# A change to a kernel

A Trainium2 kernel in Tile. Each change is traced through the code before it is run; then its result is given, and at the end why.

## The inputs

From the reference program:

~~~python
D_MODEL = 1024
BATCH = 1
SEQ = 256
DEPTH = 2
N_EVEN = (DEPTH + 1) // 2
N_ODD = DEPTH // 2
A_WIDTH = D_MODEL // 2
A_HEADS = 4
A_HEAD_DIM = A_WIDTH // A_HEADS
MLSTM_CHUNK = 128
CONV_WIDTH = 5
B_WIDTH = D_MODEL - A_WIDTH
B_GROUPS = 4
B_GROUP_DIM = B_WIDTH // B_GROUPS
SGU_CHUNK = 128
AB_IN = 4 * A_WIDTH + 4 * A_HEADS + 2 * B_WIDTH
C_HEADS = 16
C_NOPE = 64
C_ROPE = 32
C_V = 64
Q_LORA = 384
KV_LORA = 256
C_IN = Q_LORA + KV_LORA + C_ROPE
ROPE_BASE = 10000.0
Q_BLOCK = 128
D_FF = 4 * D_MODEL
EPS = 1e-6
DEPTH_2 = 1
N_HEADS = 16
HEAD_DIM = D_MODEL // N_HEADS
N_MIXERS = 2
CHUNK = 64
LEFT_CHUNKS = 8
BAND = (LEFT_CHUNKS + 1) * CHUNK
REL_CLIP = 128
N_REL = (CHUNK - 1) + REL_CLIP + 1
D_FF_2 = int(math.ceil(D_MODEL * 8 / 3 / 256) * 256)
N_A_LAYERS = (DEPTH_2 + N_MIXERS - 1) // N_MIXERS
RMS_EPS = 1e-6
_drawn_inputs = setup_inputs
def setup_inputs(seed=0):
    out = dict(first_inputs(seed))
    for name, value in second_inputs(seed + 1).items():
        if name != "x":
            out[name + "_2"] = value
    return out
def setup_inputs(seed=0):
    import zlib
    import numpy as np
    out = dict(_drawn_inputs(seed))
    spreads = {}
    factors = {'ab_norm': 2.903,
     'ab_head_g': 7.141,
     'ab_v_g': 7.022,
     'ab_bs': 7.614,
     'c_norm': 8.0,
     'c_q_g': 8.0,
     'c_kv_g': 8.0,
     'g_pre_mix_2': 3.263,
     'g_post_mix_2': 3.514,
     'g_pre_ffn_2': 3.67,
     'g_post_ffn_2': 4.847}
    for name, (base, spread) in spreads.items():
        noise = np.random.default_rng([zlib.crc32(name.encode()), seed]).standard_normal(out[name].shape)
        drawn = base * np.exp(spread * noise) if base else spread * noise
        out[name] = __import__('jax').numpy.asarray(drawn.astype(out[name].dtype))
    for name, factor in factors.items():
        out[name] = (out[name] * factor).astype(out[name].dtype)
    return out
~~~

## The kernel

This version passes the check below. Parts that the changes do not touch are left out, as marked.

~~~python
import math
from contextlib import ExitStack, nullcontext
import numpy as np
import concourse.bass as bass
import concourse.tile as tile
from concourse import mybir
from concourse._compat import with_exitstack
F32 = mybir.dt.float32
F32R = mybir.dt.float32r
BF16 = mybir.dt.bfloat16
I32 = mybir.dt.int32
AF = mybir.ActivationFunctionType
ALU = mybir.AluOpType
AX = mybir.AxisListType.X
P = 128
T = 256
D = 1024
KB = D // P
# ... lines 19 to 27 left out
_COLS = {}
# ... lines 29 to 35 left out
    _COLS[_name] = (_n, _w)
    _n += _w
NCOLS = _n
_TWO_PI = 2.0 * math.pi
def spread(ap, axis, n):
    shape = list(ap.shape)
    shape[axis] = n
    return ap.broadcast_to(shape)
# ... lines 44 to 57 left out
class Later:
# ... lines 59 to 64 left out
    def tick(self, dt):
        self.now += dt
        while self.q and self.q[0][0] <= self.now:
            self.q.pop(0)[2]()
# ... lines 69 to 71 left out
class Stream:
    RAW = 3
    BUFS = 4
    def __init__(self, tc, later, raw_pool, hl_pool, items, on_pool=()):
        nc = tc.nc
        self.tc, self.behind = tc, None
        self.on_pool = set(on_pool)
        self.nc, self.later, self.raw_pool, self.hl_pool, self.items = nc, later, raw_pool, hl_pool, items
# ... lines 80 to 96 left out
    def split(self):
        i = self.n_split
        if i >= len(self.items):
            return
        self.n_split += 1
        w = self.items[i].shape[-1]
# ... lines 103 to 107 left out
        parts = [slice(j * w // n, (j + 1) * w // n) for j in range(n)]
        eng = self.nc.gpsimd if i in self.on_pool else self.nc.vector
        def h(s):
            with self.tc.issue_after(self.behind.ins) if self.behind else nullcontext():
                self.nc.scalar.activation(hi[:, s], r[:, s], AF.Copy)
        def l(s, last):
            eng.tensor_tensor(lo[:, s], r[:, s], hi[:, s].bitcast(F32), op=ALU.subtract)
# ... lines 115 to 117 left out
        for n, s in enumerate(parts):
            steps.append(lambda s=s: h(s))
            steps.append(lambda s=s, last=n == len(parts) - 1: l(s, last))
# ... lines 121 to 132 left out
    def get(self):
        i = self.n_use
        self.n_plan = max(self.n_plan, i + 1)
        self.force(i)
        self.n_use += 1
        return self.hl.pop(i)
    def done(self, held=1, t=0.3):
        while self.n_plan < min(self.n_use + self.BUFS - held, len(self.items)):
            i = self.n_plan
            self.n_plan += 1
            for _ in range(2 * self.parts(i)):
                self.later(t, lambda i=i: self.step(i))
                t += 2.2 / self.parts(i)
@with_exitstack
def block_kernel(ctx, tc, a, out):
# ... lines 148 to 150 left out
    keep = ctx.enter_context(tc.tile_pool(name="keep", bufs=1))
    rawp = ctx.enter_context(tc.tile_pool(name="rawp", bufs=Stream.RAW))
    hlp = ctx.enter_context(tc.tile_pool(name="hlp", bufs=Stream.BUFS))
    tmp = ctx.enter_context(tc.tile_pool(name="tmp", bufs=2))
    mm = ctx.enter_context(tc.tile_pool(name="mm", bufs=4, space=bass.MemoryType.PSUM))
    aux = ctx.enter_context(tc.tile_pool(name="aux", bufs=4, space=bass.MemoryType.PSUM))
    dram = ctx.enter_context(tc.tile_pool(name="dram", bufs=1, space=bass.MemoryType.DRAM))
# ... lines 158 to 162 left out
    def auxt():
        return aux.tile([P, 512], F32, tag="aux", name="aux")
    head = keep.tile([P, NCOLS + KB * T], F32, name="head")
    cols = head[:, 0:NCOLS]
    x = head[:, NCOLS:].rearrange("p (k t) -> p k t", k=KB)
    xh = keep.tile([P, KB, T], F32R, name="xh")
# ... lines 169 to 184 stand in the diff
    def load_x(k0, k1):
        c = slice(NCOLS + k0 * T if k0 else 0, NCOLS + k1 * T)
        nc.sync.dma_start(head[:, c], a["head"][:, c])
    parts = {0: (0, 1), 1: (1, 2), 2: (2, 4), 4: (4, 6), 6: (6, 8)}
    for i in range(2):
        S.dma(parts=4, between=lambda j, i=i: load_x(*parts[4 * i + j]) if 4 * i + j in parts else None)
    S.dma()
    ident = keep.tile([P, P], F32, name="ident")
# ... lines 193 to 198 left out
    ps = auxt()
    for _ in range(WARM):
        pe.matmul(ps[:, 0:P], ones, ones, start=True, stop=True)
    warm = keep.tile([P, 1], F32, name="warm")
    act.activation(warm, ones[:, 0:1], AF.Exp)
    def sel(t, src, fill, base, cm, step, cmp):
# ... lines 205 to 210 stand in the diff
    r_col = [keep.tile([P, 2], F32, name=f"r_col{i}") for i in range(2)]
    rbc = [keep.tile([P, T], F32, name=f"rbc{i}") for i in range(2)]
    s_acc = [keep.tile([P, T], F32, name=f"s_acc{i}") for i in range(2)]
    def per_k(t, n=KB):
        return [t[:, k] for k in range(n)]
    XH, XL = per_k(xh), per_k(xl)
    state = {}
    def split_x(k, src, scale):
        act.activation(xh[:, k], src, AF.Copy, scale=scale)
        dve.scalar_tensor_tensor(xl[:, k], src, scale, xh[:, k].bitcast(F32), op0=ALU.mult,
                                 op1=ALU.subtract)
    def split_lo(k, g):
        dve.scalar_tensor_tensor(xl[:, k], x[:, k], col(g, k), xh[:, k].bitcast(F32), op0=ALU.mult,
                                 op1=ALU.subtract)
    def stat(k, src, acc, last=KB - 1, scale=1.0):
        if k == 0:
            act.activation(acc, src, AF.Square, scale=scale)
        else:
            sq = tmp.tile([P, T], F32, tag="sq", name="sq", bufs=3)
            act.activation(sq, src, AF.Square, scale=scale)
            state["sum"] = (dve if k == last else pool).tensor_tensor(acc, acc, sq, op=ALU.add)
    def colsum(acc):
        ps = auxt()
        for tt in range(2):
            pe.matmul(ps[:, tt:tt + 1], acc[:, tt * P:(tt + 1) * P], ones[:, 0:1], start=True, stop=True)
        return ps[:, 0:2]
    def rsq(dst, ps, inv_n, eps=EPS):
        v = tmp.tile([P, 2], F32, tag="v2", name="v2")
        dve.tensor_scalar(v, ps, inv_n, eps, op0=ALU.mult, op1=ALU.add)
        pool.tensor_tensor(dst, v, nhalf[:, 0:2], op=ALU.pow)
    def diag(c2, scale=None):
        dg = tmp.tile([P, 2, 2, P], F32R, tag="dg", name="dg", bufs=2)
        for tt in range(2):
            c, h = c2[:, tt:tt + 1], dg[:, 0, tt]
            if scale is not None:
                cs = tmp.tile([P, 1], F32, tag="cs", name="cs")
                dve.tensor_scalar(cs, c, scale, None, op0=ALU.mult)
                c = cs
            dve.tensor_scalar(h, ident, c, None, op0=ALU.mult)
            dve.scalar_tensor_tensor(dg[:, 1, tt], ident, c, h.bitcast(F32), op0=ALU.mult, op1=ALU.subtract)
        return dg
    def spread_rows(dst, dg):
        ps = auxt()
        for i in range(2):
            pe.matmul(ps[:, 0:T], ones_r, dg[:, i].rearrange("p a b -> p (a b)"), start=i == 0, stop=i == 1)
        S.behind = act.activation(dst, ps[:, 0:T], AF.Copy)
    def bcast(dst, c2, scale=None, dt=0.0):
        dg = diag(c2, scale)
        if dt:
# ... lines 260 to 265 stand in the diff
        pe.matmul(ps, wl, h, start=False, stop=stop)
        later.tick(0.33)
    def tgemm(h, l, nk, nm, evac, group=2, bpc=BLK, lead=0, ks=None, pre=None, psums={}):
        m = 0
        if lead:
            nch = lead * nk // BLK
            chs = [S.get() for _ in range(nch)]
            pss = [None] * lead
            ks = ks or list(range(nk))
            for j, k in enumerate(ks):
                if pre and j in pre:
                    pre[j]()
                for i in range(lead):
# ... lines 279 to 281 left out
                    wh, wl = chs[c]
                    s = slice(b * P, (b + 1) * P)
                    three(pss[i][:, 0:T], wh[:, s], wl[:, s], h[k], l[k], j == 0, j == nk - 1)
            for i in range(lead):
                evac(i, pss[i][:, 0:T].rearrange("p (a b) -> p a b", a=1))
            S.done()
            m = lead
        b = 0
        wh = wl = None
        while m < nm:
            g = min(group, nm - m)
            ps = psums.get(m, mmt)().rearrange("p (a b) -> p a b", a=2)
            for i in range(g):
                for k in range(nk):
                    if b == bpc:
                        S.done()
                        b = 0
                    if b == 0:
                        wh, wl = S.get()
                    s = slice(b * P, (b + 1) * P)
                    three(ps[:, i], wh[:, s], wl[:, s], h[k], l[k], k == 0, k == nk - 1)
                    b += 1
            evac(m, ps[:, 0:g])
            if b == bpc:
                S.done()
                b = 0
            m += g
        if b:
            S.done()
    def mgemm(h, l, nk, evac, per=4, psum=None, apart=False):
        pss = [(psum or mmt)() for _ in range(2)]
        n = nk // per
        def part(tt, k, w):
            wh, wl = w
            s = slice(k % per * 512, (k % per + 1) * 512)
            ts = slice(tt * P, (tt + 1) * P)
            pe.matmul(pss[tt], h[k][:, ts], wh[:, s], start=k == 0, stop=False)
            pe.matmul(pss[tt], h[k][:, ts], wl[:, s], start=False, stop=False)
            pe.matmul(pss[tt], l[k][:, ts], wh[:, s], start=False, stop=k == nk - 1)
            later.tick(0.65)
        if apart:
            ws = [S.get() for _ in range(n)]
            S.done(held=n, t=T0)
            for tt in range(2):
                for k in range(nk):
                    part(tt, k, ws[k // per])
                evac(tt, pss[tt])
        else:
            for c in range(n):
                w = S.get()
# ... lines 332 to 334 left out
                if c < n - 1:
                    S.done()
# ... lines 337 to 339 left out
    def tgemm_tok(h, l, nk, evac, psum, pre={}):
        pss = [[psum() for _ in range(2)] for _ in range(2)]
        def part(tt, n, k, w):
            wh, wl = w
            ts, ns = slice(tt * P, (tt + 1) * P), slice((k % 2 * 2 + n) * 512, (k % 2 * 2 + n + 1) * 512)
            ps = pss[tt][n]
            pe.matmul(ps, h[k][:, ts], wh[:, ns], start=k == 0, stop=False)
            pe.matmul(ps, h[k][:, ts], wl[:, ns], start=False, stop=False)
            pe.matmul(ps, l[k][:, ts], wh[:, ns], start=False, stop=k == nk - 1)
            later.tick(0.65)
        step = 0
        for k in range(nk - 4):
            if k % 2 == 0:
                w = S.get()
# ... lines 354 to 359 left out
            if k % 2:
                S.done()
        ws = [S.get(), S.get()]
        S.done(held=2)
        for tt in range(2):
            for n in range(2):
                for k in range(nk - 4, nk):
                    part(tt, n, k, ws[(k - nk + 4) // 2])
                evac(tt, n, pss[tt][n])
    def residual(m, ps, acc, g):
        for i in range(ps.shape[1]):
            k = m + i
            dve.tensor_tensor(x[:, k], ps[:, i], x[:, k], op=ALU.add)
            stat(k, x[:, k], acc)
            split_x(k, x[:, k], col(g, k))
    def residual_scaled(m, ps, acc, g, rb):
        for i in range(ps.shape[1]):
            k = m + i
            t = tmp.tile([P, T], F32, tag="rs", name="rs")
            dve.tensor_tensor(t, ps[:, i], rb, op=ALU.mult)
            dve.tensor_tensor(x[:, k], t, x[:, k], op=ALU.add)
            stat(k, x[:, k], acc)
            split_x(k, x[:, k], col(g, k))
    def ffn(acc_in, acc_out, g_next, extra=None, side=None):
        with tc.tile_pool(name="ffn", bufs=1) as fp:
            hh = fp.tile([P, 32, T], F32R, name="hh")
            hl = fp.tile([P, 32, T], F32R, name="hl")
            def evac(m, ps):
                g = ps.shape[1]
# ... lines 389 to 394 left out
            def chain():
                rsq(r_col[0], colsum(acc_in), 1.0 / D)
# ... lines 397 to 401 left out
            tgemm(XH, XL, KB, 32, evac, lead=4)
            tgemm(per_k(hh, 32), per_k(hl, 32), 32, 8,
                  lambda m, ps: (residual_scaled(m, ps, acc_out, g_next, rbc[0]) if extra is None
                                 else extra(m, ps, rbc[0])), group=1)
    with tc.tile_pool(name="ab", bufs=1) as ap:
        trU = ap.tile([P, P], F32, name="trU")
        trL = ap.tile([P, P], F32, name="trL")
        flip = ap.tile([P, P], F32, name="flip")
        sel(flip, ones, 0.0, -(P - 1), 1, 1, ALU.is_equal)
        sel(trU, ones, 0.0, 0, -1, 1, ALU.is_ge)
# ... lines 412 to 417 stand in the diff
        ybh = ap.tile([P, 4, T], F32R, name="ybh")
        ybl = ap.tile([P, 4, T], F32R, name="ybl")
        qk = ap.tile([P, 8, T], F32, name="qk")
        vx = ap.tile([P, 2, 4, P + 1], F32, name="vx")
        E = ap.tile([P, 8, 3, P], F32, tag="E", name="E")
        uT = ap.tile([P, 4, T], F32, name="uT")
# ... lines 424 to 435 left out
        S.split()
        S.split()
        for k in range(KB):
            g = col("ab_norm", k)
            if k % 2:
                act.activation(xh[:, k], x[:, k], AF.Copy, scale=g)
            else:
                dve.tensor_scalar(xh[:, k], x[:, k], g, None, op0=ALU.mult)
            split_lo(k, "ab_norm")
            S.step(k // 4)
# ... lines 446 to 472 stand in the diff
            act.activation(e1, G[:, :, 8:16], AF.Abs)
            act.activation(e1, e1, AF.Exp, scale=-1.0)
            S.behind = act.activation(e1, e1, AF.Ln, bias=1.0)
            dve.scalar_tensor_tensor(lf, G[:, :, 8:16], 0.0, e1, op0=ALU.min, op1=ALU.subtract)
        def gates_cumsum():
            pb = auxt()
# ... lines 479 to 487 left out
        def gates_scan():
            pa = auxt()
            pb = auxt()
            aF = state["MF"] = ap.tile([8, T], F32, tag="aF", name="aF")
            for tt in range(2):
                ts = slice(tt * P, (tt + 1) * P)
                pe.matmul(pa[0:8, ts], a_t[:, tt], ident, start=True, stop=True)
                pe.matmul(pb[0:8, ts], a_t[:, 1 - tt], flip, start=True, stop=True)
            dve.tensor_copy(aF, pa[0:8, 0:T])
            dve.tensor_copy(aB, pb[0:8, 0:T])
            dve.tensor_tensor_scan(aF, aF, aF, 0.0, op0=ALU.max, op1=ALU.max)
            dve.tensor_tensor_scan(aB, aB, aB, 0.0, op0=ALU.max, op1=ALU.max)
        def gates_tok():
            pm = auxt()
            for tt in range(2):
                ts = slice(tt * P, (tt + 1) * P)
                pe.matmul(pm[:, tt * 4:tt * 4 + 4], state["MF"][:, ts], ident[0:8, 0:4], start=True, stop=True)
                pe.matmul(pm[:, 12 - tt * 4:16 - tt * 4], aB[:, ts], ident[0:8, 4:8], start=True, stop=True)
            dve.tensor_copy(M_t[:, :, 0:4], pm[:, 0:8].rearrange("p (a b) -> p a b", a=2))
            dve.tensor_copy(Mp, pm[:, 8:16].rearrange("p (a b) -> p a b", a=2))
        def gates_flip():
            pm = auxt()
            pe.matmul(pm[:, 0:8], flip, Mp.rearrange("p a b -> p (a b)"), start=True, stop=True)
            dve.tensor_copy(M_t[:, :, 4:8], pm[:, 0:8].rearrange("p (a b) -> p a b", a=2))
            dve.tensor_tensor(ebm, state["bb"], M_t, op=ALU.add)
            act.activation(ebm, ebm, AF.Exp, scale=-1.0)
        def gates_rows():
            pm = auxt()
            for tt in range(2):
                pe.matmul(pm[0:8, tt * P:(tt + 1) * P], M_t[:, tt], ident, start=True, stop=True)
            hi = ap.tile([8, T], F32R, tag="aF", name="MRh")
# ... lines 519 to 522 left out
        def gates_E(hd):
            pm = auxt().rearrange("p (a b) -> p a b", a=2)
            for i in range(2):
                for j in range(2):
                    pe.matmul(pm[:, i], spread(id8[:, hd + i:hd + i + 1], 1, P), state["MR"][j], start=j == 0,
# ... lines 528 to 542 left out
        cpool = ctx_c = tc.tile_pool(name="cv", bufs=2)
        cv = cpool.__enter__()
# ... lines 545 to 567 left out
        with tc.tile_pool(name="mix", bufs=2) as mp:
# ... lines 569 to 670 left out
            mctx.__enter__()
            tgemm(XH, XL, KB, 4, qk_evac)
            tgemm(XH, XL, KB, 4, lambda m, ps: qk_evac(4 + m, ps))
# ... lines 674 to 679 left out
            mgemm(XH, XL, KB, vb_evac)
            mctx.__exit__(None, None, None)
# ... lines 682 to 684 left out
            tgemm(XH, XL, KB, 4, u_evac)
# ... lines 686 to 693 left out
            tgemm(XH, XL, KB, 4, oa_evac)
            for h in range(2, 4):
                later((2.0, 2.7)[h - 2], lambda h=h: ha(h))
            tgemm(YH, YL, KB, 8, lambda m, ps: residual(m, ps, s_acc[1], "ffn_norm0"), lead=4,
                  ks=[4, 5, 6, 7, 0, 1, 2, 3])
        cpool.__exit__(None, None, None)
    rope_ctx = tc.tile_pool(name="rope", bufs=1)
    rope = rope_ctx.__enter__()
    cosT = rope.tile([P, T], F32, name="cosT")
    sinT = rope.tile([P, T], F32, name="sinT")
    def rope_tables(fp):
# ... lines 705 to 712 left out
        dve.tensor_scalar(nf, ang, 1.0 / _TWO_PI, MAGIC, op0=ALU.mult, op1=ALU.add)
        dve.tensor_scalar(nf, nf, MAGIC, None, op0=ALU.subtract)
        dve.tensor_scalar(nh, nf, 1.0 / 2048, MAGIC, op0=ALU.mult, op1=ALU.add)
        dve.tensor_scalar(nh, nh, MAGIC, 2048.0, op0=ALU.subtract, op1=ALU.mult)
        dve.tensor_tensor(nf, nf, nh, op=ALU.subtract)
        for c in PI_PARTS:
            for n_ in (nh, nf):
                dve.scalar_tensor_tensor(ang, n_, -c, ang, op0=ALU.mult, op1=ALU.add)
        dve.tensor_scalar(ang, ang, PI_SAFE, -PI_SAFE, op0=ALU.min, op1=ALU.max)
        act.activation(nf, ang, AF.Abs)
        dve.tensor_scalar(nf, nf, -1.0, math.pi / 2, op0=ALU.mult, op1=ALU.add)
# ... lines 724 to 727 left out
    ffn(s_acc[1], s_acc[0], "c_norm", side=(30.0, rope_tables))
    with tc.tile_pool(name="mla", bufs=1) as ap:
        mpc = tc.tile_pool(name="mlt", bufs=2)
        mp = mpc.__enter__()
        ckv = mp.tile([P, 2, T], F32, tag="ckv", name="ckv", bufs=1)
# ... lines 733 to 736 left out
        v = ap.tile([P, 2, D], F32, name="v")
        yh = ap.tile([P, KB, T], F32R, name="yh")
        yl = ap.tile([P, KB, T], F32R, name="yl")
        r2 = ap.tile([P, 2], F32, name="r2")
        rq = ap.tile([P, 2], F32, name="rq")
        rkv = ap.tile([P, 2], F32, name="rkv")
# ... lines 743 to 748 stand in the diff
                          start=True, stop=True)
        def lat_rms(dst, key, n):
            c_stat(key)
            t = mp.tile([P, 2], F32, tag="lr", name="lr")
            dve.tensor_tensor(t, pst[key][:, 0:2], r2, op=ALU.mult)
            dve.tensor_scalar(t, t, 1.0 / n, EPS, op0=ALU.mult, op1=ALU.add)
# ... lines 755 to 764 left out
        def kv_split():
            for j in range(2):
                dve.tensor_tensor(ckv[:, j], ckv[:, j], rbc[1], op=ALU.mult)
                act.activation(ch[:, j], ckv[:, j], AF.Copy)
                dve.tensor_tensor(cl[:, j], ckv[:, j], ch[:, j].bitcast(F32), op=ALU.subtract)
        def c_evac(m, ps):
            for i in range(ps.shape[1]):
# ... lines 772 to 774 left out
                sq = tmp.tile([P, T], F32, tag="sq", name="sq", bufs=3)
                if kv:
                    act.activation(ckv[:, j], ps[:, i], AF.Copy, scale=g)
                else:
                    act.activation(ch[:, j], ps[:, i], AF.Copy, scale=g)
# ... lines 780 to 785 left out
                else:
                    n = mp.tile([P, T], F32, tag="sqa", name="sqa", bufs=2)
                    pool.tensor_tensor(n, state[key], sq, op=ALU.add)
                    state[key] = n
                if j == 1:
                    later(2.0, rkv_chain)
                if j == 4:
                    later(3.5, rq_chain)
        def c_chain():
            rsq(r_col[0], colsum(s_acc[0]), 1.0 / D)
            dve.tensor_tensor(r2, r_col[0], r_col[0], op=ALU.mult)
# ... lines 797 to 808 stand in the diff
        k2 = mp.tile([32, T], F32, tag="k2", name="k2", bufs=1)
        dve.stream_shuffle(k2, kr, SHUF)
        pool.tensor_tensor(kr, kr, cosT[0:32], op=ALU.mult)
        dve.tensor_tensor(k2, k2, sinT[0:32], op=ALU.mult)
        dve.tensor_tensor(kr, kr, k2, op=ALU.add)
        nc.sync.dma_start(kT[64:96], spread(kr.unsqueeze(1), 1, NH))
        def uq_evac(m, ps):
            if m < 4:
                for i in range(2):
                    qs = mp.tile([P, T], F32, tag="qs", name="qs")
                    q2 = mp.tile([P, T], F32, tag="q2", name="q2")
                    act.activation(qs, ps[:, i], AF.Copy)
# ... lines 821 to 823 left out
                    for j in range(4):
                        rr = slice(32 * j, 32 * j + 32)
                        (dve if j < 2 else pool).tensor_tensor(qT[64:96, 4 * (m + i) + j], qs[rr], q2[rr], op=ALU.add)
            else:
                h = 2 * (m - 4)
                q4 = qT[0:64, h:h + 4].rearrange("p (a b) t -> p a b t", b=2)
                act.activation(q4[:, :, 0], ps[0:64], AF.Copy)
                act.activation(q4[:, :, 1], ps[64:128], AF.Copy)
        tgemm(per_k(ch, 5)[2:5], per_k(cl, 5)[2:5], 3, 12, uq_evac, bpc=12)
        def uk_evac(m, ps):
            h = 2 * m
            k4 = kT[0:64, h:h + 4].rearrange("p (a b) t -> p a b t", b=2)
            act.activation(k4[:, :, 0], ps[0:64], AF.Copy)
# ... lines 837 to 839 left out
        mpc.__exit__(None, None, None)
        mpc = tc.tile_pool(name="mls", bufs=2)
        mp = mpc.__enter__()
        st_p, st_t = {}, {}
        def sc(h):
# ... lines 845 to 847 left out
            mx = mp.tile([P, 2], F32, tag="mx", name="mx", bufs=3)
            sm = mp.tile([P, 2], F32, tag="sm", name="sm", bufs=4)
            pr = mp.tile([P, 2, T], F32, tag="pr", name="pr", bufs=4)
            dve.tensor_reduce(mx, ps, axis=AX, op=ALU.max)
            dve.tensor_tensor(mx, mx, nsrq, op=ALU.mult)
            for qt in range(2):
                S.behind = act.activation(pr[:, qt], ps[:, qt], AF.Exp, scale=srq[:, qt:qt + 1],
# ... lines 855 to 861 left out
        def tr(h):
            pr, sm = st_p.pop(h)
            ps = auxt().rearrange("p (a b) -> p a b", a=2)
            for kt in range(2):
                for qt in range(2):
                    pe.transpose(ps[:, kt, qt * P:(qt + 1) * P], pr[:, qt, kt * P:(kt + 1) * P], ident)
            pT = mp.tile([P, 2, T], F32, tag="pT", name="pT", bufs=2)
            (act.activation(pT, ps, AF.Copy) if h % 2 else dve.tensor_copy(pT, ps))
            st_t[h] = pT
        def pv(h):
            pT = st_t.pop(h)
            if h % 2 == 0:
                state["o"] = auxt()
            o = state["o"]
            rr = slice(64 * (h % 2), 64 * (h % 2) + 64)
            for kt in range(2):
                pe.matmul(o[rr, 0:T], v[:, kt, h * 64:(h + 1) * 64], pT[:, kt], start=kt == 0, stop=kt == 1)
            if h % 2:
                j = h // 2
                act.activation(yh[:, j], o[:, 0:T], AF.Copy)
# ... lines 882 to 891 left out
        wh, wl = S.get()
        for n in range(2):
            for tt in range(2):
                ts = slice(tt * P, (tt + 1) * P)
                ps = auxt()
                for k in range(2):
                    s = slice(k * D + n * 512, k * D + n * 512 + 512)
                    pe.matmul(ps, ch[:, k, ts], wh[:, s], start=k == 0, stop=False)
                    pe.matmul(ps, ch[:, k, ts], wl[:, s], start=False, stop=False)
                    pe.matmul(ps, cl[:, k, ts], wh[:, s], start=False, stop=k == 1)
                act.activation(v[:, tt, n * 512:(n + 1) * 512], ps, AF.Copy)
                if n + tt:
                    attend(n + n * tt + (1 - n) * (tt - 1))
        S.done()
        for i in range(3, NH):
            attend(i)
        tgemm(per_k(yh), per_k(yl), KB, 8, lambda m, ps: residual(m, ps, s_acc[1], "ffn_norm1"), lead=4,
# ... lines 909 to 914 stand in the diff
    def final_evac(m, ps, rb):
        for i in range(ps.shape[1]):
            k = m + i
            t = tmp.tile([P, T], F32, tag="rs", name="rs")
            dve.tensor_tensor(t, ps[:, i], rb, op=ALU.mult)
            dve.tensor_tensor(x[:, k], t, x[:, k], op=ALU.add)
            split_x(k, x[:, k], gfp[:, k:k + 1])
# ... lines 922 to 924 left out
    def post_norm(tt):
        v = tmp.tile([P, 1], F32, tag="v1", name="v1")
        dve.tensor_scalar(v, ss[:, tt, 0:1], ss[:, tt, 1:2], EPS, op0=ALU.add, op1=ALU.add)
        pool.tensor_tensor(r1[:, tt:tt + 1], v, nhalf[:, 0:1], op=ALU.pow)
    b2 = ctx.enter_context(tc.tile_pool(name="b2", bufs=1))
    xt = b2.tile([P, 2, D], F32, name="xt")
    mg = head[:, NCOLS:].rearrange("p (a b) -> p a b", a=2)
    ss = b2.tile([P, 2, 2], F32, name="ss")
    ss2 = b2.tile([P, 2, 2], F32, name="ss2")
    r1 = b2.tile([P, 2], F32, name="r1")
    def row(i):
        t = b2.tile([P, D], F32, tag="row", name="row")
        act.dma_start(t, a["rows"][:, i].broadcast_to([P, D]))
        return t
    fin_row = row(0)
    def square(src, acc, scale):
        sq = tmp.tile([P, 512], BF16, tag="sq", name="junk", bufs=3)
        act.activation(sq, src, AF.Square, scale=scale, accum_out=acc)
    RD = D ** -0.5
    with tc.tile_pool(name="cra", bufs=1) as ap, tc.tile_pool(name="crt", bufs=2) as mp:
# ... lines 945 to 949 left out
        pool.tensor_copy(ext[:, 0:127], spread(rel[:, 0:1], 1, 127))
        pool.tensor_copy(ext[:, 127:319], rel)
        pool.tensor_copy(ext[:, 319:383], spread(rel[:, 191:192], 1, 64))
# ... lines 953 to 960 left out
        v = ap.tile([P, 2, D], F32, tag="v", name="v")
        yh = ap.tile([P, KB, T], F32R, name="yh")
        yl = ap.tile([P, KB, T], F32R, name="yl")
        R = ap.tile([P, 2], F32, name="R")
        def qk_chain():
            rf = r_col[0]
            c0, c1 = colsum(s_acc[0]), colsum(s_acc[1])
            rsq(rf, c0, 1.0 / D)
            t = mp.tile([P, 2], F32, tag="lr", name="lr")
            dve.tensor_tensor(t, rf, rf, op=ALU.mult)
            dve.tensor_tensor(t, t, c1, op=ALU.mult)
            rsq(R, t, 1.0 / D)
# ... lines 973 to 975 left out
        def x_tok(tt, b):
            ps = auxt()
            ns = slice(b * 512, (b + 1) * 512)
            for i in range(4):
                pe.transpose(ps[:, i * P:(i + 1) * P], x[:, 4 * b + i, tt * P:(tt + 1) * P], ident)
            dve.scalar_tensor_tensor(xt[:, tt, ns], ps, r_col[0][:, tt:tt + 1], fin_row[:, ns], op0=ALU.mult,
# ... lines 982 to 998 left out
        tgemm(XH, XL, KB, 16, qk_out, lead=4, psums={4: auxt})
# ... lines 1000 to 1061 left out
        mgemm(XH, XL, KB, v_evac(1), psum=auxt)
# ... lines 1063 to 1068 left out
        def wo_evac_(tt, n, ps):
            ns = slice(n * 512, (n + 1) * 512)
# ... lines 1071 to 1073 left out
            dve.tensor_tensor(mg[:, tt, ns], ps, mix_row[:, ns], op=ALU.mult)
            if n:
                for b in range(2):
                    bs = slice(b * 512, (b + 1) * 512)
                    dve.scalar_tensor_tensor(xt[:, tt, bs], mg[:, tt, bs], r1[:, tt:tt + 1], xt[:, tt, bs],
                                             op0=ALU.mult, op1=ALU.add)
                later(3.2, lambda: hot(x_feat, tt, 0))
                later(3.6, lambda: hot(x_feat, tt, 1))
        def x_feat(tt, b):
            ps = auxt()
            ts = slice(tt * P, (tt + 1) * P)
            for i in range(4):
                k = 4 * b + i
                pe.transpose(ps[:, i * P:(i + 1) * P], xt[:, tt, k * P:(k + 1) * P], ident)
            for i in range(4):
                k = 4 * b + i
                p, g = ps[:, i * P:(i + 1) * P], col("g_pre_ffn", k)
                S.behind = act.activation(xh[:, k, ts], p, AF.Copy, scale=g)
                dve.scalar_tensor_tensor(xl[:, k, ts], p, g, xh[:, k, ts].bitcast(F32), op0=ALU.mult,
                                         op1=ALU.subtract)
            if b:
                for n in range(2):
                    square(xt[:, tt, n * 512:(n + 1) * 512], ss2[:, tt, n:n + 1], RD)
        mctx = tc.manual_schedule(engines={mybir.EngineType.PE})
        mctx.__enter__()
        tgemm_tok(per_k(yh), per_k(yl), KB, wo_evac, mmt,
                  pre={2: lambda: attend(16),4: lambda: attend(17),6: lambda: attend(18),7: lambda: attend(19)})
    with tc.tile_pool(name="swi", bufs=1) as ap, tc.tile_pool(name="swt", bufs=2) as mp:
# ... lines 1102 to 1104 left out
        gt = ap.tile([P, 2, 512], F32, name="gt")
        r2d = ap.tile([P, 2], F32, name="r2d")
        def gu_out(j, pg_, pu):
            t = mp.tile([P, T], F32, tag="gt", name="gt")
            u = mp.tile([P, T], F32, tag="gu", name="gu")
# ... lines 1110 to 1112 left out
            act.activation(hh[:, j], u, AF.Copy)
            dve.tensor_tensor(hl[:, j], u, hh[:, j].bitcast(F32), op=ALU.subtract)
        def gate_tok(tt, ps):
            act.activation(gt[:, tt], ps, AF.Silu, scale=r_col[1][:, tt:tt + 1])
        def up_tok(tt, ps):
            dve.tensor_tensor(gt[:, tt], ps, gt[:, tt], op=ALU.mult)
            later(1.2, lambda: gu_feat(tt))
        def gu_feat(tt):
            ps = auxt()
            ts = slice(tt * P, (tt + 1) * P)
            for i in range(4):
                pe.transpose(ps[:, i * P:(i + 1) * P], gt[:, tt, i * P:(i + 1) * P], ident)
            p = ps.rearrange("p (a b) -> p a b", a=4)
            act.activation(hh[:, 0:4, ts], p, AF.Copy)
            dve.tensor_tensor(hl[:, 0:4, ts], p, hh[:, 0:4, ts].bitcast(F32), op=ALU.subtract)
        def gu_chain():
            v = mp.tile([P, 2], F32, tag="v", name="v")
            dve.tensor_tensor(v, ss2[:, :, 0], ss2[:, :, 1], op=ALU.add)
# ... lines 1131 to 1134 left out
        mgemm(XH, XL, KB, gate_tok, apart=True)
        mctx.__exit__(None, None, None)
        mgemm(XH, XL, KB, up_tok, apart=True)
        tgemm(XH, XL, KB, 2 * NF - 8, lambda m, ps: gu_out(4 + m // 2, ps[:, 0], ps[:, 1]))
        ffn_row = row(2)
        def down_evac(tt, n, ps):
            ns = slice(n * 512, (n + 1) * 512)
            square(ps, ss[:, tt, n:n + 1], r2d[:, tt:tt + 1])
            if n:
                post_norm(tt)
# ... lines 1145 to 1156 stand in the diff
    b = w.reshape(k // P, P, m // P, P).transpose(2, 0, 1, 3).reshape(-1, P, P)
    n = b.shape[0] // bpc
    return np.ascontiguousarray(b.reshape(n, bpc, P, P).transpose(0, 2, 1, 3).reshape(n, P, bpc * P))
def _rows(w, per=4):
    k, m = w.shape
    b = w.reshape(k // P // per, per, P, m // 512, 512).transpose(3, 0, 2, 1, 4)
    return np.ascontiguousarray(b.reshape(-1, P, per * 512))
def _full(w):
    k, m = w.shape
    return np.ascontiguousarray(w.reshape(k // P // 2, 2, P, m).transpose(0, 2, 1, 3).reshape(-1, P, 2 * m))
# ... lines 1167 to 1172 stand in the diff
    f = np.float32
    i = {k: np.asarray(v) for k, v in i.items()}
    o = {}
    xt = i["x"][0].T.reshape(KB, P, T).transpose(1, 0, 2)
# ... lines 1177 to 1183 stand in the diff
    o["w_va"] = _rows(w[:, 1024:1536])
    o["w_oa"] = _blocks(w[:, 1536:2048])
    o["w_u"] = _blocks(w[:, 2064:2576])
    o["w_vb"] = _rows(w[:, 2576:3088])
    o["w_ab_out"] = _blocks(i["ab_w_out"][0])
    o["gate_b"] = np.ascontiguousarray(i["ab_gate_b"][0][gperm].reshape(1, 16))
    o["bs"] = np.ascontiguousarray(i["ab_bs"][0].reshape(1, 4, P))
    o["wsT"] = np.ascontiguousarray(i["ab_ws"][0].transpose(2, 0, 1))
    for l in range(2):
        o[f"w1_{l}"] = _blocks(i["ffn_w1"][l])
        o[f"w2_{l}"] = _blocks(i["ffn_w2"][l])
    w = i["c_w_in"][0]
    cin = np.concatenate([w[:, 384:640], w[:, 0:384]], axis=1)
# ... lines 1197 to 1203 stand in the diff
    o["w_uk"] = _blocks(w[:, :, :64].reshape(256, 1024))
    o["w_uv"] = _flat(w[:, :, 64:].reshape(256, 1024))[None]
    o["w_c_out"] = _blocks(i["c_w_out"][0])
    w = i["w_qkv_2"][0]
    o["w_qk2"] = _blocks(w[:, :2048])
    o["w_v2"] = _rows(w[:, 2048:])
    o["w_o2"] = _full(i["w_o_2"][0])
    gu = np.stack([i["w_gate_2"][0].reshape(D, -1, P), i["w_up_2"][0].reshape(D, -1, P)], axis=2)
    o["w_gu4"] = np.concatenate([_rows(i["w_gate_2"][0][:, :512]), _rows(i["w_up_2"][0][:, :512])])
    o["w_gu"] = _blocks(gu[:, 4:].reshape(D, 2 * DFF2 - 1024))
    o["w_down"] = _full(i["w_down_2"][0])
    o["rows"] = np.ascontiguousarray(np.stack([i["final_norm"], i["g_post_mix_2"][0], i["g_post_ffn_2"][0]])[None])
    o["rel_rev"] = np.ascontiguousarray(i["rel_bias_2"][0][:, ::-1])
    freq = (f(10000.0) ** (-np.arange(16, dtype=f) / f(16))).astype(f)
    sign = np.r_[-np.ones(16, f), np.ones(16, f)]
    parts = {
        "ab_norm": _col(i["ab_norm"][0]), "c_norm": _col(i["c_norm"][0]),
# ... lines 1221 to 1223 left out
        "conv": i["ab_conv"][0][:, qkp].reshape(40, P).T, "head_g": _col(i["ab_head_g"][0]),
        "v_g": _col(i["ab_v_g"][0]), "freq": np.tile(freq, 8)[:, None], "sign": np.tile(sign, 4)[:, None],
    }
    o["head"] = np.ascontiguousarray(np.concatenate([parts[n] for n in _COLS] + [xt.reshape(P, -1)], axis=1).astype(f))
    return o
def _build(nc, arrays):
    args = {}
    for n, v in arrays.items():
        args[n] = nc.dram_tensor(f"in_{n}_dram", v.shape, mybir.dt.from_np(v.dtype), kind="ExternalInput").ap()
    out = nc.dram_tensor("out_0_dram", (P, 2, D), F32, kind="ExternalOutput").ap()
    with tile.TileContext(nc, schedule_with_timeline_sim=True) as tc:
        block_kernel(tc, args, out)
def kernel(**inputs):
# ... lines 1237 to 1241 left out
    r = run_bass_kernel_spmd(nc, [{f"in_{n}_dram": v for n, v in arrays.items()}], core_ids=[0])
    y = r.results[0]["out_0_dram"]
    return np.ascontiguousarray(y.transpose(1, 0, 2)).reshape(1, T, D)
~~~

## The check

Each version is built for the chip and then run in the instruction-level simulator with its race detector on. The run must end, and the outputs must be finite and agree with the reference within bounds. A version can fail by a data race, a semaphore race, a deadlock, NaN or inf, wrong values, a read of memory that it has not written, or a refusal by the build. The simulator fills memory that was never written with NaN and refuses most reads of bytes that still belong to an earlier tile. Tile gives a tile its slot at its first write; tiles of one tag take their slots in the order in which the code first writes them, while other ready work may be reordered; a deadlock over slots is found when the kernel is built. The race detector takes semaphore waits and drains, with what follows from them, as order. Queue order serves between TensorE's matmuls and transposes, except in the row-tile case below; on another engine it does not order a compute instruction's write after an earlier compute instruction's read, whatever the distance. It also counts as data races, when nothing orders them, two engines on one PSUM bank and 32-partition quadrant, reads included; two matmuls from different row tiles of one tiling mode into one bank and quadrant; and two Pool instructions in which different Q7 cores both read or both write the same 16 partitions, the cores being counted from each operand's start partition. A wait on an engine's compute instruction covers its earlier compute instructions. Most reads of SBUF or PSUM bytes last written under another tensor's name are refused, padding included.

## Change 1, to the kernel above

~~~diff
--- before.py
+++ after.py
@@ -169,16 +169,13 @@
     xl = keep.tile([P, KB, T], F32R, name="xl")
     items = []
     on_pool = []
-    for n in ("w_va", "w_gates", "w_qk01", "w_qk23", "w_vb", "w_u", "w_oa", "w_ab_out", "w1_0", "w2_0", "w_cin",
-              "w_ckr", "w_uq", "w_uk", "w_uv", "w_c_out", "w1_1", "w2_1", "w_qk2", "w_v2",
+    for n in ("w_va", "w_qk01", "w_qk23", "w_vb", "w_u", "w_oa", "w_ab_out", "w1_0", "w2_0", "w_cin",
+              "w_uq", "w_uk", "w_uv", "w_c_out", "w1_1", "w2_1", "w_qk2", "w_v2",
               "w_o2", "w_gu4", "w_gu", "w_down"):
         first = len(items)
-        if n in ("w_ckr", "w_gates"):
-            items.append(a[n])
-        else:
-            items += [a[n][i] for i in range(a[n].shape[0])]
-            if n == "w_cin":
-                items[-1] = items[-1][:, 0:KB * P]
+        items += [a[n][i] for i in range(a[n].shape[0])]
+        if n == "w_cin":
+            items[-1] = items[-1][:, 0:KB * P]
         on_pool += [first + i for i in ON_POOL.get(n, ())]
     later = Later()
     S = Stream(tc, later, rawp, hlp, items, on_pool)
@@ -205,6 +202,11 @@
         pool.affine_select(t, src, pattern=[[step, t.shape[-1]]], compare_op=cmp, fill=fill,
                            base=base, channel_multiplier=cm)
     sel(ident, ones, 0.0, 0, 1, -1, ALU.is_equal)
+    first_ctx = tc.tile_pool(name="first", bufs=1)
+    fold = first_ctx.__enter__().tile([P, 32], F32, name="fold")
+    pool.tensor_tensor(fold, ident[:, 0:32], ident[:, 32:64], op=ALU.add)
+    for i in range(2, 4):
+        pool.tensor_tensor(fold, fold, ident[:, 32 * i:32 * i + 32], op=ALU.add)
     def col(name, j):
         o = _COLS[name][0] + j
         return cols[:, o:o + 1]
@@ -260,6 +262,17 @@
             later(dt, lambda: spread_rows(dst, dg))
         else:
             spread_rows(dst, dg)
+    def thin(w, g):
+        o = _COLS[g][0]
+        ws = tmp.tile([P, T], F32, tag="rs", name="ws").rearrange("p (k c) -> p k c", k=KB)
+        dve.tensor_tensor(ws, w, spread(cols[:, o:o + KB].unsqueeze(2), 2, 32), op=ALU.mult)
+        ps = auxt()
+        for i in range(2):
+            for q in range(4):
+                k = 4 * i + q
+                pe.matmul(ps[32 * q:32 * q + 32, 0:T], ws[:, k], x[:, k], start=i == 0, stop=i == 1)
+        later.tick(1.0)
+        return ps[:, 0:T]
     def three(ps, wh, wl, h, l, start, stop):
         pe.matmul(ps, wh, h, start=start, stop=False)
         pe.matmul(ps, wh, l, start=False, stop=False)
@@ -412,6 +425,7 @@
         sel(trL, ones, 0.0, 0, 1, -1, ALU.is_ge)
         id8 = ap.tile([8, 8], F32R, name="id8")
         pool.tensor_copy(id8, ident[0:8, 0:8])
+        wg = ap.tile([P, KB, 32], F32, name="wg")
         gb = ap.tile([P, 16], F32, name="gb")
         bsr = ap.tile([P, 4, P], F32, name="bsr")
         wsT = ap.tile([P, 4, P], F32, name="wsT")
@@ -446,27 +460,22 @@
             S.step(k // 4)
             stat(k, x[:, k], s_acc[0], last=None)
         with tc.issue_after(state["sum"].ins):
+            pool.dma_start(wg, a["w_gates"])
             pool.dma_start(gb, a["gate_b"].broadcast_to([P, 16]))
             pool.dma_start(bsr, a["bs"].broadcast_to([P, 4, P]))
             pool.dma_start(wsT, a["wsT"])
         S.split()
         r = r_col[0]
-        gt = ap.tile([16, T], F32, tag="aF", name="gt")
+        gt = ap.tile([P, T], F32, tag="aF", name="gt")
         def r_chain():
             rsq(r, colsum(s_acc[0]), 1.0 / D)
             bcast(rbc[0], r, dt=2.0)
         def gates():
-            gw, gl = S.get()
-            pgt = auxt()
-            for k in range(KB):
-                s = slice(k * 16, (k + 1) * 16)
-                three(pgt[0:16, 0:T], gw[:, s], gl[:, s], xh[:, k], xl[:, k], k == 0, k == KB - 1)
-            S.behind = act.activation(gt, pgt[0:16, 0:T], AF.Copy)
-            S.done()
+            S.behind = act.activation(gt, thin(wg, "ab_norm"), AF.Copy)
         def gates_r():
             pg = auxt()
             for tt in range(2):
-                pe.transpose(pg[:, tt * 16:(tt + 1) * 16], gt[:, tt * P:(tt + 1) * P], ident[0:16, 0:16])
+                pe.matmul(pg[:, tt * 16:(tt + 1) * 16], gt[:, tt * P:(tt + 1) * P], fold[:, 0:16], start=True, stop=True)
             for tt in range(2):
                 dve.scalar_tensor_tensor(G[:, tt], pg[:, tt * 16:(tt + 1) * 16], r[:, tt:tt + 1], gb,
                                          op0=ALU.mult, op1=ALU.add)
@@ -743,6 +752,8 @@
         srq = ap.tile([P, 2], F32, name="srq")
         nsrq = ap.tile([P, 2], F32, name="nsrq")
         pst = {"kv": auxt(), "q": auxt()}
+        wkr = mp.tile([P, KB, 32], F32, tag="wkr", name="wkr", bufs=1)
+        act.dma_start(wkr, a["w_ckr"])
         def c_stat(key):
             for tt in range(2):
                 pe.matmul(pst[key][:, tt:tt + 1], state[key][:, tt * P:(tt + 1) * P], ones[:, 0:1],
@@ -797,12 +808,10 @@
             bcast(rbc[0], r_col[0], dt=2.5)
         later(4.0, c_chain)
         tgemm(XH, XL, KB, 5, c_evac, lead=4, psums={4: auxt})
-        wh, wl = S.get()
+        kr4 = tmp.tile([P, T], F32, tag="rs", name="kr4")
+        act.activation(kr4, thin(wkr, "c_norm"), AF.Copy)
         pk = auxt()
-        for k in range(KB):
-            s = slice(k * 32, (k + 1) * 32)
-            three(pk[0:32, 0:T], wh[:, s], wl[:, s], xh[:, k], xl[:, k], k == 0, k == KB - 1)
-        S.done()
+        pe.matmul(pk[0:32, 0:T], fold, kr4, start=True, stop=True)
         SHUF = [(i + 16) % 32 for i in range(32)]
         kr = mp.tile([32, T], F32, tag="kr", name="kr", bufs=1)
         dve.tensor_tensor(kr, pk[0:32, 0:T], rbc[0][0:32], op=ALU.mult)
@@ -909,6 +918,7 @@
               pre={0: lambda: attend(16), 1: lambda: attend(17), 3: lambda: attend(18), 5: lambda: attend(19)})
         mpc.__exit__(None, None, None)
     rope_ctx.__exit__(None, None, None)
+    first_ctx.__exit__(None, None, None)
     gfp = keep.tile([P, KB], F32, name="gfp")
     o1, o2 = _COLS["final_norm"][0], _COLS["g_pre_mix"][0]
     dve.tensor_tensor(gfp, cols[:, o1:o1 + 8], cols[:, o2:o2 + 8], op=ALU.mult)
@@ -1145,12 +1155,13 @@
             dve.scalar_tensor_tensor(mg[:, tt, ns], ps, r_col[1][:, tt:tt + 1], ffn_row[:, ns], op0=ALU.mult,
                                      op1=ALU.mult)
             if n:
-                for b in range(2):
-                    bs = slice(b * 512, (b + 1) * 512)
-                    y = ap.tile([P, 512], F32, tag="y", name="y", bufs=4)
-                    dve.scalar_tensor_tensor(y, mg[:, tt, bs], r1[:, tt:tt + 1], xt[:, tt, bs],
+                y = ap.tile([P, D], F32, tag="y", name="y", bufs=2)
+                for eng, c0, c1 in ((pool, 0, 256), (dve, 256, 512), (dve, 512, D)):
+                    eng.scalar_tensor_tensor(y[:, c0:c1], mg[:, tt, c0:c1], r1[:, tt:tt + 1], xt[:, tt, c0:c1],
                                              op0=ALU.mult, op1=ALU.add)
-                    (nc.sync if b else act).dma_start(out[:, tt, bs], y)
+                for n in range(2):
+                    ns = slice(n * 512, (n + 1) * 512)
+                    (act if n else nc.sync).dma_start(out[:, tt, ns], y[:, ns])
         tgemm_tok(per_k(hh, NF), per_k(hl, NF), NF, down_evac, auxt)
 def _blocks(w, bpc=BLK):
     k, m = w.shape
@@ -1167,6 +1178,10 @@
 def _flat(w):
     k, m = w.shape
     return np.ascontiguousarray(w.reshape(k // P, P, m).transpose(1, 0, 2).reshape(P, -1))
+def _thin(w):
+    o = np.zeros((P, KB, 32), w.dtype)
+    o[:, :, :w.shape[1]] = w.reshape(KB, P, -1).transpose(1, 0, 2)
+    return o
 def _col(v):
     return v.reshape(-1, P).T
 def _layout(i):
@@ -1177,7 +1192,7 @@
     o["pos"] = np.ascontiguousarray(i["positions"].astype(np.int32).reshape(1, T))
     w = i["ab_w_in"][0]
     gperm = [*range(0, 4), *range(8, 12), *range(4, 8), *range(12, 16)]
-    o["w_gates"] = _flat(w[:, 2048:2064][:, gperm])
+    o["w_gates"] = _thin(w[:, 2048:2064][:, gperm])
     qkp = np.concatenate([np.r_[512 + h * P:512 + h * P + P, h * P:h * P + P] for h in range(4)])
     o["w_qk01"] = _blocks(w[:, :1024][:, qkp[:512]])
     o["w_qk23"] = _blocks(w[:, :1024][:, qkp[512:]])
@@ -1197,7 +1212,7 @@
     b = cin.reshape(KB, P, 5, P).transpose(2, 0, 1, 3).reshape(-1, P, P)
     b = np.concatenate([b, np.zeros((8, P, P), f)])
     o["w_cin"] = np.ascontiguousarray(b.reshape(3, BLK, P, P).transpose(0, 2, 1, 3).reshape(3, P, BLK * P))
-    o["w_ckr"] = _flat(w[:, 640:672])
+    o["w_ckr"] = _thin(w[:, 640:672])
     w = i["c_w_uq"][0].reshape(384, NH, 96)
     o["w_uq"] = _blocks(np.concatenate([w[:, :, 64:].reshape(384, 512), w[:, :, :64].reshape(384, 1024)], axis=1), 12)
     w = i["c_w_ukv"][0].reshape(256, NH, 128)
~~~

### Trace

1. The hunks in order.
- Items: `w_gates` and `w_ckr` leave the weight stream.
- `fold` [P,32] in a new pool `first`, built by Pool from `ident`.
- `thin(w, g)`: a `tmp` tile of tag "rs", one `aux` bank, eight matmuls, one tick.
- `wg` [P,8,32] in the `ab` pool, loaded on the Pool queue.
- `gt` grows from 16 to 128 partitions (tag "aF"). `gates` uses `thin`, and `gates_r` multiplies by `fold`.
- `wkr` in `mlt`, loaded on the ACT queue.
- `kr4` (tag "rs") and a fold matmul into `pk`.
- `first_ctx` is closed after `rope_ctx`.
- The final store: `y` is [P,D] with two buffers, and three slices are computed, one on Pool.
- Host: `_thin` replaces `_flat` for the two weights.

2. Stream order. `w_va` has 512/512 × 8/4 = 2 items, so item 2 is now the first of `w_qk01`. The loop `S.step(k // 4)` still serves items 0 and 1 only, and the third `S.split()` takes item 2, 2048 columns like its neighbours. Both removed items lose exactly one `S.get()` and one `S.done()`. Does `w_cin` stay aligned? `lead=4` takes 4·8/16 = 2 chunks, and the remaining eight blocks take the third item, cut to `KB * P`. The closing `if b: S.done()` ends it. The next get is `w_uq`, as the list says. The order holds.

3. `fold`. `fold[p, j]` is the sum over i of `ident[p, 32i+j]`, which is 1 where p mod 32 = j. All Pool operands start at partition 0, so each Q7 core stays in its own 16 partitions, and `ident` comes from Pool's `affine_select` through a Tile dependency. Nothing reads `fold` before the fourth term: Tile tracks the in-place adds.

4. Pool nesting. `first` opens before `ab`; `ab`, `cv`, `rope`, the first `ffn` and `mla` open and close inside it; `rope_ctx` exits and then `first_ctx`; `b2` opens afterwards. The order is last in, first out. The growth is 128 bytes for `fold` and 1 KiB each for `wg` and `wkr`; the total cannot be formed from the printed lines.

5. `thin`, the arithmetic. `ws` is 256 columns viewed as 8 × 32, equal to `w[p,k,c] · g[p,k]`; `o:o+KB` covers the eight columns that `col(g, k)` reads. Trips: i=0, q=0 multiplies k=0 into partitions 0–31; i=0, q=3 takes k=3 into 96–127; i=1, q=0 takes k=4 onto 0–31; the last takes k=7. Does the `start` of q=1 clear the sum of q=0, in the same bank? The Trainium skill's PSUM page says `first_mm` clears the bank only over the 32-partition quadrants the matmul writes. Each quadrant has one start and one accumulating matmul, so the partial sums survive.

6. `thin`, the tiling. Every matmul contracts 128 partitions, so all share one row tile; only column tiles differ. The Trainium skill's TensorE page places output start partitions at 0/32/64/96, and these are those. The rule about different row tiles is not touched. `ws` and `x` are both F32, so both operands match.

7. `x` at each call. For the gates `x` is still the input, with `ab_norm` folded into the weights where it was formerly in `xh`. For `kr` it is the residual after the first `ffn`, for which `xh` was `x · c_norm`. The next write of `x` is `residual` after `w_c_out`, later in the code, so Tile orders it.

8. Folding. `gates_r` computes out[t,c] = Σ gt[p,t]·fold[p,c], the sum over the four quadrants: the gate. Columns 16–31 of `wg` are zeros from `_thin`. All 128 partitions of `gt` are written by the copy. `pk[0:32]` = foldᵀ·`kr4`, shape 32 × T. The values agree with the old products.

9. Slots. `kr4` is named before `thin` makes `ws`, both tag "rs" with two buffers. Slots are given at first write: `ws` first, then `kr4`, in a second slot. `gt`, `aF` and `MRh` share one slot; `gt` is last read in `gates_r`, and `aF` is written in `gates_scan`. The width per partition is T in all three, so the slot does not grow.

10. Banks in `mla`. `aux` has four, and around `thin` `kv`, the fifth column of `w_cin` (`psums={4: auxt}`) and the `thin` result each take one; `q` is first written later, by `rq_chain`. Could a callback hold the thin bank forever? Its evacuation is an ACT copy that waits for the eight matmuls and for `kr4`'s "rs" slot, not for a later callback, so it frees independently. `pk` then takes a freed bank. No cycle shows.

11. Ticks. The removed gemms gave 8 × 0.33 = 2.64 each; `thin` gives 1.0 before its copy is emitted. A callback reading `gt` is therefore less able than before to come early. In `mla`, `c_chain` at 4.0 and its spread at 6.5 fall inside the lead's 10.6, so `rbc[0]` is set before `kr` reads it. `rq_chain` and `kv_split` still have 36 × 0.33 ≈ 11.9 of the `uq` gemm. The scheduling of the gates' callbacks stands in left-out lines.

12. New DMAs. `wg` is [P,8,32] against a host array of that shape; `thin` waits on it through Tile. `wkr` takes space freed by `ffn`, whose accesses precede it in the code, so its wait points backwards.

13. Final store. `y` takes 2 × 4 KiB where it took 4 × 2 KiB. Pool writes columns 0–255, DVE 256–511 and 512–1023: disjoint. The first store reads 0–511 and waits for both engines. Rebinding `n` and `ns` happens after their last use. Is `scalar_tensor_tensor` legal on Pool? Operands `mg`, `r1`, `xt` and `y` are all SBUF, so the PSUM ban is not met, and `r1` is written on the same cores' partitions. The Trainium skill does not say whether Pool takes this operation; no printed line uses it there.

14. Weighing. Values, order and slots close. The riskiest accesses are the four quadrant accumulations in one bank, closed by the per-quadrant zero region, and the Pool `scalar_tensor_tensor`, whose acceptance by the build stays the one open point. No printed line leads to a failure, so the forecast is that the version passes, with a build refusal as the main alternative.

Verdict before the run: it passes the check (chance of passing: 70 in 100).

### Result

The version was refused by the build.

~~~text
ValueError: I-9909: Engine Pool is invalid for TensorScalarPtr instruction. Must be DVE. A scalar_tensor_tensor runs only on the Vector engine (DVE), and the compiler refuses the program. Use nc.vector.scalar_tensor_tensor
  line 1250, in _build: block_kernel(tc, args, out)
  line 1165, in block_kernel: tgemm_tok(per_k(hh, NF), per_k(hl, NF), NF, down_evac, auxt)
  line 381, in tgemm_tok: evac(tt, n, pss[tt][n])
  line 1160, in down_evac: eng.scalar_tensor_tensor(y[:, c0:c1], mg[:, tt, c0:c1], r1[:, tt:tt + 1], xt[:, tt, c0:c1],
~~~

## Trying a fix

Step 13 names this fault and leaves it open: `eng` is `pool` for columns 0 to 256, so the `scalar_tensor_tensor` of `down_evac` becomes a Pool TensorScalarPtr, refused with I-9909 at line 1160. Pool needs another instruction form; `tensor_tensor` with a spread `r1` keeps its share there.

~~~diff
--- before.py
+++ after.py
@@ -1157,6 +1157,8 @@
             if n:
                 y = ap.tile([P, D], F32, tag="y", name="y", bufs=2)
-                for eng, c0, c1 in ((pool, 0, 256), (dve, 256, 512), (dve, 512, D)):
-                    eng.scalar_tensor_tensor(y[:, c0:c1], mg[:, tt, c0:c1], r1[:, tt:tt + 1], xt[:, tt, c0:c1],
+                pool.tensor_tensor(y[:, 0:256], mg[:, tt, 0:256], spread(r1[:, tt:tt + 1], 1, 256), op=ALU.mult)
+                pool.tensor_tensor(y[:, 0:256], y[:, 0:256], xt[:, tt, 0:256], op=ALU.add)
+                for c0, c1 in ((256, 512), (512, D)):
+                    dve.scalar_tensor_tensor(y[:, c0:c1], mg[:, tt, c0:c1], r1[:, tt:tt + 1], xt[:, tt, c0:c1],
                                              op0=ALU.mult, op1=ALU.add)
                 for n in range(2):
~~~

Pool now runs only `tensor_tensor`, which it already runs for `fold`, and a spread column is already read by `pool.tensor_copy` for `ext`. The product and the sum are the same, no tile is added, and all operands start at partition 0, so each core keeps its partitions. Tile orders the in-place add. The remaining risk is a second fault in scheduling or in the run, which the early refusal hid, such as one in `thin` or its slots. Chance of passing: 82 in 100.

The patched version passed the check.

The run confirms that the build takes the two Pool `tensor_tensor` calls and that the outputs agree; the patched version was not run on a chip. The patch cures the fault and keeps Pool's 256 columns, at the price of one more Pool instruction for each `tt`, two in all. The forecast's "Pool now runs only `tensor_tensor`" holds for this store alone: printed lines also give Pool `tensor_copy` and `affine_select`. No other printed place needs mending.

## Why change 1 failed

The rule that decides the case comes from the build's message: a `scalar_tensor_tensor` runs only on the Vector engine. Shapes, slots and values play no part in it. Before the change, the lines of the final store called `dve.scalar_tensor_tensor` for both halves, so the rule was met.

On a chip. The build refuses this version, so no program exists and nothing reaches a chip.

The trace in hindsight. Step 13 asked the right question, "Is `scalar_tensor_tensor` legal on Pool?", and argued from operand memory: all operands are in SBUF, "so the PSUM ban is not met". Being free of one ban does not make the operation exist on that engine. The step then noted that "no printed line uses it there" and drew nothing from it. Step 14 called it "the one open point", named a build refusal only as the main alternative, and still forecast a pass. Its sentence "No printed line leads to a failure" was false: the printed entry `(pool, 0, 256)` leads to the refusal.

The printed kernel gave a sign: every `scalar_tensor_tensor` in its printed lines is called on `dve`, while the printed calls on `pool` are `tensor_tensor`, `tensor_copy`, `affine_select` and `dma_start`. That sign should have weighed more in the verdict.

Steps 5, 6 and 8 hold on the quadrant accumulations and the folding. The patched version keeps `thin`, `fold`, `wg`, `wkr` and `kr4` as the change wrote them, and it passed the check.

To carry over. When a change moves an elementwise operation to another engine, check that the engine accepts that very instruction, not only that its operands lie in a memory the engine can reach. For `scalar_tensor_tensor`, the build accepts only the Vector engine.
